# A change to a kernel

A Trainium2 kernel in Tile. Each change is traced through the code before it is run; then its result is given, and at the end why.

## The inputs

From the reference program:

~~~python
D_MODEL = 1024
BATCH = 1
SEQ = 256
DEPTH = 2
N_META = 16
HG_HEADS = 8
HG_DK = 128
HG_DV = D_MODEL // HG_HEADS
HG_DIM_K = HG_HEADS * HG_DK
HG_DIM_V = HG_HEADS * HG_DV
CHUNK = 16
PAD_FRONT = (-N_META) % CHUNK
CONV_DIM = D_MODEL
CONV_WIDTH = 31
D_FF = 2816
N_EXPERTS = 8
TOP_K = 2
D_FF_EXPERT = 3584
N_DENSE = (DEPTH + 1) // 2
N_MOE = DEPTH // 2
DN_ALPHA = (2 * DEPTH) ** 0.25
DN_BETA = (8 * DEPTH) ** -0.25
LN_EPS = 1e-5
RMS_EPS = 1e-6
OFF_Q = 0
OFF_F = OFF_Q + HG_DIM_K
OFF_I = OFF_F + HG_DIM_K
OFF_OG = OFF_I + HG_DIM_V
OFF_CV = OFF_OG + HG_DIM_V
OFF_CG = OFF_CV + CONV_DIM
OFF_GA = OFF_CG + CONV_DIM
OFF_GB = OFF_GA + D_MODEL
IN_COLS = OFF_GB + D_MODEL
kernel_name = "hgrn2_conformer_gated_moe_deepnorm"
~~~

The reference program's inputs, by name, type and shape:

~~~text
x: float32 [1, 256, 1024]
meta_tokens: float32 [16, 1024]
ln_in_g: float32 [1024]
ln_in_b: float32 [1024]
w_in: float32 [2, 1024, 8192]
lower_bounds: float32 [2, 1024]
hg_norm_g: float32 [2, 1024]
w_hg_out: float32 [2, 1024, 1024]
conv_w: float32 [2, 31, 1024]
conv_b: float32 [2, 1024]
conv_ln_g: float32 [2, 1024]
conv_ln_b: float32 [2, 1024]
w_conv_out: float32 [2, 1024, 1024]
w_out: float32 [2, 1024, 1024]
ln1_g: float32 [2, 1024]
ln1_b: float32 [2, 1024]
ffn_w_gate: float32 [1, 1024, 2816]
ffn_w_up: float32 [1, 1024, 2816]
ffn_w_down: float32 [1, 2816, 1024]
moe_router: float32 [1, 1024, 8]
moe_w_gate: float32 [1, 8, 1024, 3584]
moe_w_up: float32 [1, 8, 1024, 3584]
moe_w_down: float32 [1, 8, 3584, 1024]
ln2_g: float32 [2, 1024]
ln2_b: float32 [2, 1024]
~~~

## The kernel

This version passes the check below. Parts that the changes do not touch are left out, as marked.

~~~python
from contextlib import ExitStack
import concourse.bass as bass
import concourse.tile as tile
from concourse import mybir
from concourse.masks import make_identity
F32 = mybir.dt.float32
F32R = mybir.dt.float32r
I32 = mybir.dt.int32
U8 = mybir.dt.uint8
AF = mybir.ActivationFunctionType
ALU = mybir.AluOpType
AX = mybir.AxisListType
PSUM = bass.MemoryType.PSUM
P = 128
D = 1024
KB = D // P
NM = 16
S = 256
T = NM + S
NH = 8
TAPS = 31
PADL = TAPS - 1
FF = 2816
NE = 8
FFE = 3584
ALPHA = 4.0 ** 0.25
LN_EPS = 1e-5
# ... lines 28 to 33 stand in the diff
MID = 3
BP = (2, 3, 3, 4)
ORD = (0, 0), (0, 1), (1, 0)
FIRST = NE - 1
ORDER = [0, 2, 3, 4, 5, 6, 7]
WIDE = [0] * 21 + [1] * 21
G23, GSL, GW = (0, 4), (2, 3), (3, 1)
LATE = 3
CUT = 768
WARM = 22, 4, 11, 14, 13
VECS = ["lower_bounds", "hg_norm_g", "conv_b", "conv_ln_g", "conv_ln_b",
        "ln1_g", "ln1_b", "ln2_g", "ln2_b"]
def f32(ap):
    return ap.bitcast(F32)
class Halves:
    def __init__(self, tiles):
        self.t = tiles
    def blk(self, b, lo=0, hi=None):
        t = self.t[b // 4]
        return t[:, b % 4, lo:t.shape[2] if hi is None else hi]
# ... lines 54 to 65 left out
class Tables:
    LOG, SIG, SILU = "natural_log_exp_and_others", "sigmoid_and_others", "silu_and_others"
    SETS = {AF.Exp: (LOG,), AF.Ln: (LOG,), AF.Sigmoid: (SIG,), AF.Silu: (SILU,), AF.Tanh: (SILU, SIG)}
# ... lines 69 to 75 left out
    def activation(self, out, in_, func, **k):
        self.need(func)
        return self.eng.activation(out, in_, func, **k)
class Trunk:
    def __init__(self, ctx, tc, I, out):
        self.ctx, self.tc, self.nc, self.I, self.out = ctx, tc, tc.nc, I, out
# ... lines 82 to 85 left out
        self.hs = pool("halves", 17)
# ... lines 87 to 90 left out
        self.ps = pool("psum", 3, space=PSUM)
# ... lines 92 to 94 left out
        self.stream, self.fill, self.pend = [], [], []
        self.t_pe = self.t_dve = 0.0
        self.V = Priced(self.nc.vector, self)
        self.A = Tables(self.nc.scalar)
    def name(self, s="t"):
        self.n += 1
        return f"{s}{self.n}"
    def half(self, n, dt=F32, nm="hs", k=4):
        return self.hs.tile([P, k, n], dt, tag="hs", name=self.name(nm))
    def wide(self, n):
        return self.hs.tile([P, 4, n], F32, tag="wide", name=self.name("wide"), bufs=2)
    def halves(self, n, dt=F32, nm="hs"):
        return Halves([self.half(n, dt, nm), self.half(n, dt, nm)])
    def tmp(self, shape, dt=F32):
        return self.tp.tile(shape, dt, tag="tmp", name=self.name("tmp"))
    def mm(self, shape=(P, 512)):
        return self.ps.tile(list(shape), F32, tag="mm", name=self.name("mm"))
    def ca(self, shape=(P, 512)):
        return self.pc.tile(list(shape), F32, tag="ca", name=self.name("ca"))
    def st(self, shape=(P, 512)):
        return self.pst.tile(list(shape), F32, tag="st", name=self.name("st"))
    def warm(self, n):
        ps = self.ca((P, P))
        for _ in range(n):
# ... lines 119 to 121 left out
    def pump(self):
        for _ in range(1 if self.fill else 2):
            if self.stream:
                try:
                    next(self.stream[0])
                except StopIteration:
                    self.stream.pop(0)
        self.t_dve = max(self.t_dve, self.t_pe - 6.0)
        while self.fill and self.t_dve < self.t_pe - 2.0:
            try:
                next(self.fill[0])
            except StopIteration:
                self.fill.pop(0)
    def drain(self):
        while self.stream:
            try:
                next(self.stream[0])
            except StopIteration:
                self.stream.pop(0)
    def finish_fill(self):
        while self.fill:
            try:
                next(self.fill[0])
            except StopIteration:
                self.fill.pop(0)
    def flush(self):
        pend, self.pend = self.pend, []
        for f in pend:
            f()
    def split_half(self, hi, lo, src):
        self.A.activation(hi, src, AF.Copy, scale=0.5)
        self.V.scalar_tensor_tensor(lo, src, 0.5, f32(hi), op0=ALU.mult, op1=ALU.subtract)
    def split(self, hi, lo, src, eng=None):
        self.A.activation(hi, src, AF.Copy)
        (eng or self.V).tensor_tensor(lo, src, f32(hi), op=ALU.subtract)
    def plan(self):
        I = self.I
        u = []
        def piece(w, a, b, c0):
            u.append(w[a:b, c0:c0 + CW].rearrange("(k p) n -> p k n", p=P))
# ... lines 162 to 168 left out
        def layer(l):
            wi = I["w_in"][l]
            mat = {n: (wi, i * D) for i, n in enumerate(["Q", "F", "I", "OG", "CV", "CG", "GA", "GB"])}
            mat["CO"], mat["HO"], mat["WO"] = [(I[n][l], 0) for n in ("w_conv_out", "w_hg_out", "w_out")]
            at = lambda n, j: (mat[n][0], mat[n][1] + j * CW)
# ... lines 174 to 177 left out
            while order:
                if order[0] in (("CG", 0), ("CO", 0)):
                    both(at(*order.pop(0)), at(*order.pop(0)))
# ... lines 181 to 197 left out
    def load_ahead(self, upto):
        while len(self.loaded) < min(upto, len(self.units)):
            src = self.units[len(self.loaded)]
            src = src() if callable(src) else src
            if self.in_hs(len(self.loaded)):
                t = self.hs.tile([P, GR], F32, tag="hs", name=self.name("raw"))
# ... lines 204 to 220 left out
            hi = self.wp.tile([P, GR], F32R, tag="whi", name=self.name("whi"))
            lo = self.wp.tile([P, GR], F32R, tag="wlo", name=self.name("wlo"))
# ... lines 223 to 241 left out
    def take(self, n):
        i = self.used
        self.used += n
        self.prep(self.used)
        return [(hi[:, k, :], lo[:, k, :]) for hi, lo in self.ready[i:i + n] for k in range(hi.shape[1])]
    def gemm(self, x, lo, n, evac, psums=None, start=True, stop=True, kmap=None, kouter=False, before=None):
# ... lines 248 to 251 left out
        ps = psums or [self.mm((P, n)) for _ in range(2)]
        its = [(i, c) for i in range(k) for c in range(2)] if kouter else [(i, c) for c in range(2) for i in range(k)]
        for j, (i, c) in enumerate(its):
# ... lines 255 to 258 left out
            first, last = start and i == 0, stop and i == k - 1
# ... lines 260 to 271 left out
    def gemm_both(self, x, n, evacs, other, before=None):
        nc = self.nc
        ps = [[f((P, n)) for _ in range(2)] for f in (self.mm, other)]
        for i in range(KB):
# ... lines 276 to 280 left out
            for part, y in ORD:
                for u in range(2):
                    for c in range(2):
                        first, last = i == 0 and (part, y) == ORD[0], i == KB - 1 and (part, y) == ORD[2]
# ... lines 285 to 294 left out
    def consts(self):
        nc, cp, I = self.nc, self.cp, self.I
        self.ident = cp.tile([P, P], F32, name="ident")
# ... lines 298 to 306 left out
        nc.gpsimd.iota(a, pattern=[[1, P]], base=0, channel_multiplier=0)
        nc.gpsimd.iota(b, pattern=[[0, P]], base=0, channel_multiplier=1)
# ... lines 309 to 326 left out
    def params(self):
        nc, cp, I = self.nc, self.cp, self.I
        first = self.tmp([2 * KB, P])
        for i, nm in enumerate(("ln_in_g", "ln_in_b")):
            nc.scalar.dma_start(first[i * KB:(i + 1) * KB], I[nm].rearrange("(b p) -> b p", p=P))
        raw = self.hs.tile([P, 5, P], F32, tag="hs", name="params")
# ... lines 333 to 404 left out
        nc, I = self.nc, self.I
# ... lines 406 to 408 left out
            t = self.hs.tile([P, D], F32, tag="hs", name=self.name("xt"))
# ... lines 410 to 417 left out
        (last, _, k), (t0, _, _), (t1, _, _) = self.xt
# ... lines 419 to 425 left out
        self.A.activation(t0, t0, AF.Identity, scale=rs0, bias=nm)
# ... lines 427 to 430 left out
        pt = self.st()
# ... lines 432 to 451 left out
    def norm_sums(self, s, r, first, eng=None):
# ... lines 453 to 472 left out
        self.A.activation(v, v, AF.Ln, bias=self.eps[:, 0:1])
        self.A.activation(rs, v, AF.Exp, scale=-0.5)
# ... lines 475 to 481 left out
    def post_norm(self, r, s, g, b):
# ... lines 483 to 502 left out
        self.A.activation(v, v, AF.Ln, bias=self.eps[:, 0:1])
        self.A.activation(rs, v, AF.Exp, scale=-0.5)
        for i in range(1, ahead):
            shift(i)
        low = []
# ... lines 508 to 525 left out
        self.A.activation(r.blk(i), f32(h[0].blk(i)), AF.Copy, scale=ALPHA)
# ... lines 527 to 529 left out
        self.V.tensor_tensor(x, x, ps, op=ALU.add)
        if b < KB - 1:
            self.norm_sums(s, x, b == 0)
    def conv(self, l, u, ready, s, t0, n, out):
        nc = self.nc
        cw = self.cw[l]
        for j in range(4):
# ... lines 537 to 540 left out
            for tap in range(TAPS):
                for c in range(2):
                    b = 2 * j + c
                    src = u.blk(b, t0 + tap, t0 + tap + n)
# ... lines 545 to 555 left out
        for _ in range(2):
# ... lines 557 to 573 left out
    def forget(self, l, j, f, k):
        def evac(i, ps):
            ff, kk = f[:, (2 * j + i) % 4, :], k[:, (2 * j + i) % 4, :]
            self.A.activation(ff, ps, AF.Sigmoid)
            self.A.activation(kk, ps, AF.Sigmoid, scale=-1.0)
            if l:
                lb, om = self.lb[:, 2 * j + i:2 * j + i + 1], self.omlb[:, 2 * j + i:2 * j + i + 1]
                self.A.activation(ff, ff, AF.Identity, scale=om, bias=lb)
                self.A.activation(kk, kk, AF.Copy, scale=om)
        return evac
    def values(self, i, ps, j):
# ... lines 585 to 588 left out
        def turn():
            pt = self.ca()
            for b in range(2):
                nc.tensor.transpose(pt[:, b * P:(b + 1) * P], self.vals[i][:, b * P:(b + 1) * P], self.ident)
            self.A.activation(self.v[:, :, 2 * j + i, :], pt[:, :S].rearrange("p (b v) -> p b v", b=2), AF.Copy)
            if a == 3:
                self.pend.append(turn_tail)
# ... lines 596 to 600 left out
    def attention(self, hf, f, k, q):
# ... lines 602 to 604 left out
        banks = {}
# ... lines 606 to 609 left out
        def products(h, r=1):
            b = banks[h, r] = []
            p = self.ca()
            n = P - h if h >= 8 else P
            at = 0
            for w in (slice(0, P), slice(P, S)):
                d = p[:n, at:at + 2 * P].rearrange("p (a n) -> p a n", a=4)
                qw = runs(q, w, h, r)
                for i in range(4):
                    nc.tensor.matmul(d[:, i, :], k[:, i, w.start:w.start + n], qw[:, i], start=True, stop=True)
                at += 2 * P
                b.append(d)
                self.t_pe += 0.8
            if h <= 8:
                d = self.ca((P, 2 * NM))[:4 * NM]
                nc.tensor.matmul(d, kt.rearrange("p a t -> p (a t)"), runs(q, slice(S, T), h, r), start=True, stop=True)
                b.append(d.rearrange("p (a n) -> p a n", a=4))
                self.t_pe += 0.2
# ... lines 628 to 642 left out
        def join(h):
            def parts(x):
# ... lines 645 to 649 left out
            last = lambda x: x[:, :, h - 1:h] if h <= 8 else x[:, :, :, h - 1:h]
            (fl, fr), (kl, _), (_, qr) = parts(f), parts(k), parts(q)
            fl, fr = last(fl), last(fr)
# ... lines 653 to 675 left out
        hs = (1, 2, 4, 8, 16, 32, 64)
        even, odd = [lambda x, r=r: x.rearrange("p a (m r) -> p a m r", r=2)[:, :, :, r] for r in range(2)]
        def times(x, y):
            V.tensor_tensor(x, x, y, op=ALU.mult)
# ... lines 680 to 730 left out
    def mixer(self, l, h, before=None, residual=None):
# ... lines 732 to 742 left out
        sg = {}
# ... lines 744 to 827 left out
    def ffn(self, h):
# ... lines 829 to 832 left out
        hid = Halves(gh), Halves(gl)
# ... lines 834 to 867 left out
    def spread_rows(self, *names):
# ... lines 869 to 874 left out
        def part(r, dst):
# ... lines 876 to 881 left out
    def router_weights(self):
# ... lines 883 to 887 left out
        part = cp.tile([P, 2, NE], F32, name="rwp")
# ... lines 889 to 898 left out
        res += [self.hs.tile([P, D], F32, tag="wide", name=self.name("res"), bufs=2) for _ in range(2)]
# ... lines 900 to 908 left out
    def out_proj1(self, mx, res):
        nc = self.nc
        st = self.cp.tile([P, 2, 4, 6], F32, name="st1")
        lt = [self.st((P, NE)) for _ in range(2)]
        self.logit = self.cp.tile([P, 2, NE], F32, name="logit")
        def logits(j):
            pt = self.ca((P, 2, 2, P))
            for i in range(2):
                for tt in range(2):
                    k = 2 * j + i
                    nc.tensor.transpose(pt[:, i, tt, :], res[tt][:, k * P:(k + 1) * P], self.ident)
            t = self.tmp([P, 2, S])
            self.A.activation(t, pt.rearrange("p i t n -> p i (t n)"), AF.Copy)
            def f():
                for i in range(2):
                    k = 2 * j + i
                    for tt in range(2):
                        nc.tensor.matmul(lt[tt], t[:, i, tt * P:(tt + 1) * P], self.rw[:, 0, k, :], start=k == 0, stop=k == KB - 1)
            return f
        late = []
        for j in range(4):
            w = self.take(2)
            ps = [self.mm((P, CW)) for _ in range(2)]
            def products(k, tt):
                a = mx[0].blk(k, tt * P, (tt + 1) * P), mx[1].blk(k, tt * P, (tt + 1) * P)
                nc.tensor.matmul(ps[tt], a[0], w[k][0], start=k == 0, stop=False)
                nc.tensor.matmul(ps[tt], a[0], w[k][1], start=False, stop=False)
                nc.tensor.matmul(ps[tt], a[1], w[k][0], start=False, stop=k == KB - 1)
            if j == 0:
                for k in range(KB):
                    for tt in range(2):
                        products(k, tt)
            for tt in range(2):
                for k in range(KB if j else 0):
                    products(k, tt)
                v = res[tt][:, j * CW:(j + 1) * CW]
                nc.vector.tensor_tensor(v, ps[tt], v, op=ALU.add)
                nc.vector.bn_stats(st[:, tt, j, :], v)
                if tt == 0:
                    self.flush()
                    self.prep(self.used + SPLIT - 2)
                    if j:
                        late.append(logits(j - 1))
                elif late:
                    late.pop()()
# ... lines 954 to 957 left out
        for tt in range(2):
            nc.vector.bn_aggr(mv[:, tt], st[:, tt].rearrange("p c s -> p (c s)"))
        self.A.activation(rs, mv[:, :, 1], AF.Ln, bias=self.eps[:, 0:1])
        self.A.activation(rs, rs, AF.Exp, scale=-0.5)
# ... lines 962 to 965 left out
        w, z = slice(0, CUT), slice(CUT, D)
        def centre(tt, c):
            v.scalar_tensor_tensor(res[tt][:, c], res[tt][:, c], mv[:, tt, 0:1], g[:, c], op0=ALU.subtract, op1=ALU.mult)
        def scale(tt, c):
            v.scalar_tensor_tensor(res[tt][:, c], res[tt][:, c], rs[:, tt:tt + 1], b[:, c], op0=ALU.mult, op1=ALU.add)
# ... lines 971 to 973 left out
        centre(1, slice(0, D))
# ... lines 975 to 977 left out
        nc.gpsimd.tensor_tensor(res[0][:, w], res[0][:, w], b[:, w], op=ALU.add)
        for tt in range(2):
            lg = self.logit[:, tt]
            v.scalar_tensor_tensor(lg, lt[tt], rs[:, tt:tt + 1], self.rsum[:, 1], op0=ALU.mult, op1=ALU.add)
            v.scalar_tensor_tensor(lg, self.rsum[:, 0], nm[:, tt:tt + 1], lg, op0=ALU.mult, op1=ALU.add)
        self.affine = [lambda: scale(1, slice(0, D)), lambda: (centre(0, z), scale(0, z))]
        return res
    def moe_consts(self):
        nc, cp, I = self.nc, self.cp, self.I
        self.iota = cp.tile([P, 2 * P], F32, name="iota")
        nc.gpsimd.iota(self.iota, pattern=[[1, 2 * P]], base=0, channel_multiplier=0, allow_small_or_imprecise_dtypes=True)
        self.fold = cp.tile([P, SLIM], F32, name="fold")
        for i in range(2):
            nc.vector.tensor_copy(self.fold[i * SLIM:(i + 1) * SLIM], self.ident[i * SLIM:(i + 1) * SLIM, i * SLIM:(i + 1) * SLIM])
        self.count_all, self.count_before = [cp.tile([P, P], F32R, name=nm) for nm in ("count_all", "count_before")]
        t = self.tmp([P, P])
# ... lines 994 to 1002 left out
        self.rt = cp.tile([P, KB, NE], F32, name="rt")
        nc.gpsimd.dma_start(self.rt, I["moe_router"][0].rearrange("(k p) e -> p k e", p=P))
    def rank(self, out, x):
        v = self.nc.vector
        n = x.shape[1]
        sh = [P, n, NE, NE]
        gt, eq = self.tmp(sh), self.tmp(sh)
        xj, xe = x[:, :, None, :].to_broadcast(sh), x[:, :, :, None].to_broadcast(sh)
        v.tensor_tensor(eq, xj, xe, op=ALU.is_equal)
        v.tensor_tensor(gt, xj, xe, op=ALU.is_gt)
        v.tensor_tensor(eq, eq, self.tie[:, None].to_broadcast(sh), op=ALU.mult)
        v.tensor_tensor(gt, gt, eq, op=ALU.add)
        v.tensor_reduce(out, gt, axis=AX.X, op=ALU.add)
    def route(self):
        nc, cp = self.nc, self.cp
        v = nc.vector
        small = lambda nm, sh, dt=F32: cp.tile(sh, dt, name=nm)
# ... lines 1020 to 1022 left out
        nt, pp = self.st((P, 1, NE)), self.ca((P, 2, NE))
# ... lines 1024 to 1030 left out
        key, self.key = small("key", [P, 2, NE]), small("keyp", [P, 2, NE])
        v.scalar_tensor_tensor(key, pp, 1.0, f32(sel), op0=ALU.add, op1=ALU.mult)
        v.tensor_scalar(key, key, -1.0, None, op0=ALU.add)
        cnt = small("cnt", [P, 1, NE])
        at = small("at", [P, NE, NE])
        def sorted_by_count(out, x):
            n = x.shape[1]
            t = self.tmp([P, n, NE, NE])
            v.tensor_tensor(t, at[:, None].to_broadcast([P, n, NE, NE]), x[:, :, None, :].to_broadcast([P, n, NE, NE]),
                            op=ALU.mult)
            v.tensor_reduce(out, t, axis=AX.X, op=ALU.add)
        by, er = small("by", [P, 1, NE]), small("er", [P, 1, NE])
        ei, n = small("ei", [P, 2, NE]), small("ein", [P, 2, NE], I32)
        self.index, self.expert, self.count = n[:, 0], {}, n[:, 1]
        def ranks():
            v.tensor_copy(cnt, nt)
            v.tensor_copy(by, cnt)
            v.memset(by[:, :, FIRST:FIRST + 1], 2.0 * S)
            self.rank(er, by)
        def experts():
            v.tensor_tensor(at, er.to_broadcast([P, NE, NE]), self.iota[:, :NE, None].to_broadcast([P, NE, NE]), op=ALU.is_equal)
            sorted_by_count(ei[:, 0:1], self.iota[:, None, :NE])
            sorted_by_count(ei[:, 1:2], cnt)
            v.tensor_copy(n, ei)
        order = [ranks, experts, lambda: sorted_by_count(self.key, key), lambda: self.overflow(ei[:, 1])]
        exps, rest = self.gates(lg, f32(sel), sorted_by_count)
        self.exps, self.late = exps, [*order, rest]
# ... lines 1058 to 1069 stand in the diff
        mx, ex, sm = small("mx", [P, 2]), small("ex", [P, 2, NE]), small("sm", [P, 2])
        self.gate = small("gatep", [P, 2, NE])
        def exps():
            v.tensor_reduce(mx, lg, axis=AX.X, op=ALU.max)
            v.tensor_tensor(ex, lg, mx[:, :, None].to_broadcast([P, 2, NE]), op=ALU.subtract)
            self.A.activation(ex, ex, AF.Exp)
            self.A.need(AF.Silu)
        def rest():
            v.tensor_tensor(ex, ex, sel, op=ALU.mult)
            v.tensor_reduce(sm, ex, axis=AX.X, op=ALU.add)
            v.reciprocal(sm, sm)
            v.tensor_tensor(ex, ex, sm[:, :, None].to_broadcast([P, 2, NE]), op=ALU.mult)
            sorted_by_count(self.gate, ex)
# ... lines 1083 to 1090 left out
    def moe_units(self, seq):
        I = self.I
        def piece(kind, p, g, h):
            e = self.expert_of(p)
            e = bass.ds(e, 1) if p else slice(e, e + 1)
            if kind == "d":
                r = (4 * g + h) * P
                src = I["moe_w_down"][0, e, r:r + P, :]
            else:
                src = I["moe_w_gate" if kind == "g" else "moe_w_up"][0, e, 2 * h * P:(2 * h + 2) * P, g * 512:(g + 1) * 512]
            return src.rearrange("e (k p) n -> p (e k) n", p=P)
        return [lambda a=(kind, p, g, h): piece(*a) for kind, p, g in seq for h in range(4)]
    @staticmethod
    def moe_seq(positions, wide=(), last=None):
        extra = [(kind, 1, g) for g in range(G) for kind in "gud"]
        wide = list(wide)
        seq = []
        for p in positions:
            for g in range(G):
                seq += [("g", p, g), ("u", p, g)]
                if g and (p != last or g < G - LATE):
                    seq.append(("d", p, g - 1))
                for _ in range(wide.pop(0) if wide else 0):
                    seq.append(extra.pop(0))
            seq += [("d", p, g) for g in range(G - 1 if p != last else G - LATE - 1, G)]
        return seq
# ... lines 1117 to 1126 stand in the diff
        n = len(ps)
        per = D // (n * P)
        xs, box = {}, {"left": KB}
        def slice_(k):
            def f():
                if k % per == 0:
                    xs[k // per] = self.hs.tile([P, per, n, P], F32R, tag="hs", name=self.name("xg"))
                oh = box["oh"]
                pt = self.ca((P, n, 2, SLIM))
                for part in range(2):
                    for tt in range(2):
                        nc.tensor.matmul(pt[:, :, part, :], self.parts[part][tt][:, k * P:(k + 1) * P],
                                         oh[:, tt], start=tt == 0, stop=tt == 1)
                dst = xs[k // per][:, k % per].rearrange("p n (a s) -> p n a s", a=2)
                def evac():
                    box["left"] -= 1
                    if k % 2:
                        self.A.activation(dst, pt, AF.Copy)
                    else:
                        nc.vector.tensor_copy(dst, pt)
                self.pend.append(evac)
                if now:
                    self.flush()
            return f
        for i, p in enumerate(ps):
            self.x[p] = [lambda k, i=i: xs[k // per][:, k % per, i, :], box, i]
        todo = [lambda: box.update(oh=self.one_hot(ps, key, SLIM))] + [slice_(k) for k in range(KB)]
# ... lines 1154 to 1156 left out
        else:
            self.tasks += todo
    def gather(self, ps, key, width, now=False, first=None):
        nc = self.nc
        n = len(ps) * width
        per = D // width
        xs, box = {}, {"left": KB}
        def tiles():
            box["oh"] = self.one_hot(ps, key, width)
            for p in ps:
                for part in range(2):
                    for j in range(KB // per):
                        xs[p, part, j] = self.hs.tile([P, per, width], F32R, tag="hs", name=self.name("xg"))
            if first:
                first()
        def slice_(kk, part):
            def f():
                src, oh = self.parts[part], box["oh"]
                pt = self.ca((P, 2, len(ps), width))
                for i in range(2):
                    k = 2 * kk + i
                    for tt in range(2):
                        nc.tensor.matmul(pt[:, i], src[tt][:, k * P:(k + 1) * P], oh[:, tt], start=tt == 0, stop=tt == 1)
                def evac():
                    box["left"] -= 1
                    for i, p in enumerate(ps):
                        dst = xs[p, part, 2 * kk // per][:, 2 * kk % per:2 * kk % per + 2, :]
                        if part:
                            self.A.activation(dst, pt[:, :, i], AF.Copy)
                        else:
                            nc.vector.tensor_copy(dst, pt[:, :, i])
                self.pend.append(evac)
                if now:
                    self.flush()
            return f
        for i, p in enumerate(ps):
            self.x[p] = [[lambda k, part=part, p=p: xs[p, part, k // per][:, k % per, :] for part in range(2)], box, i]
        todo = [tiles] + [slice_(kk, part) for part in range(2) for kk in range(4)]
        if now:
            for f in todo:
# ... lines 1197 to 1268 stand in the diff
        for s, y in zip(self.sum, ys):
            for c in range(2):
                w = s[:, c * 512:(c + 1) * 512]
                if g == 0:
                    self.A.activation(w, y[c], AF.Copy)
                else:
                    self.nc.vector.tensor_tensor(w, w, y[c], op=ALU.add)
# ... lines 1276 to 1316 stand in the diff
            return
        s = self.sg[p]
        def turn():
            pt = self.ca((P, 2, 4, SLIM))
            for j, x in enumerate((s, t)):
                for i in range(4):
# ... lines 1323 to 1329 stand in the diff
                self.hid[p, g] = fs
            self.pend.append(act)
        self.pend2.append(turn)
    def turned(self, oh, i, m, keep=False):
        x = f32(oh[:, :, i])
        box = []
        if oh.shape[3] == SLIM:
            t = self.tmp([P, 2, 2, SLIM])
            self.nc.vector.tensor_copy(t, x[:, :, None, :].to_broadcast([P, 2, 2, SLIM]))
            x = t.rearrange("p t a s -> p t (a s)")
        def turn():
            box.append(self.four(F32R)[:, :m * 2 * P].rearrange("p (m t s) -> p m t s", m=m, t=2) if keep else
                       self.tmp([P, m, 2, P], F32R))
            pt = self.ca((P, m, 2, P))
            for j in range(m):
                for tt in range(2):
                    self.nc.tensor.transpose(pt[:, j, tt, :], x[:, tt, j * P:(j + 1) * P], self.ident)
            self.pend.append(lambda: self.A.activation(box[0], pt, AF.Copy))
        return box, turn
    def turn_ahead(self, p):
        _, box, i = self.x[p]
        self.ot[p], turn = self.turned(box["oh"], i, 1, True)
        self.tasks.append(turn)
    def finish(self, p):
        nc = self.nc
        ys = self.y.pop(p)
        _, box, i = self.x[p]
        oh = box["oh"]
        width = oh.shape[3]
        parts = []
        for y in ys:
            yh, yl = [self.hs.tile([P, D], F32R, tag="hs", name=self.name("ys")) if self.y_hs or len(ys) == 2 else self.four(F32R)
                      for _ in range(2)]
            for c in range(2):
                w = slice(c * 512, (c + 1) * 512)
                self.split(yh[:, w], yl[:, w], y[c])
            parts.append((yh, yl))
        m = len(ys)
        if p in self.ot:
            ot, todo = self.ot.pop(p), []
        else:
            ot, turn = self.turned(oh, i, m)
            todo = [turn]
        def back(tt, c):
            def f():
                w = slice(c * 512, (c + 1) * 512)
                z = self.ca((P, 512))
                k = 0
                for j in range(m):
                    for part in parts[j]:
                        nc.tensor.matmul(z, ot[0][:, j, tt, :], part[:, w], start=k == 0, stop=k == 2 * m - 1)
                        k += 1
                a = self.acc[tt][:, w]
                self.pend.append(lambda: nc.vector.scalar_tensor_tensor(a, z, self.gate[:, tt, p:p + 1], a,
                                                                        op0=ALU.mult, op1=ALU.add))
            return f
        work = todo + [back(tt, c) for tt in range(2) for c in range(2)]
        self.tasks = self.tasks + work if p == 1 else work + self.tasks
    def second(self):
        late, self.pend2 = self.pend2, []
# ... lines 1390 to 1395 stand in the diff
            while self.x[p][1]["left"]:
                if self.pend:
                    self.flush()
                else:
                    self.tasks.pop(0)()
            self.moe_item(kind, p, g, p in wide, p in slim)
            self.second()
            for i in range(4 if n < ahead else 1):
                if self.tasks:
                    if i:
                        self.flush()
                    self.tasks.pop(0)()
                    if n < ahead:
                        self.flush()
        while self.pend or self.pend2 or self.tasks:
            self.flush()
            self.second()
            if self.tasks:
                self.tasks.pop(0)()
    def moe(self, ht):
        nc = self.nc
        self.x, self.y, self.hid, self.sg, self.tasks, self.pend2, self.acc = {}, {}, {}, {}, [], [], ht
        late = []
        self.prep(self.used + SPLIT, late)
        key = self.route()
        slim = range(4, NE)
        seq = self.moe_seq(ORDER, WIDE, ORDER[-1])
        hh, hl = [[self.hs.tile([P, D], F32R, tag="hs", name=self.name("hp")) for _ in range(2)] for _ in range(2)]
        self.A.activation(hh[1], ht[1], AF.Copy)
        w, z = slice(0, CUT), slice(CUT, D)
        def rest():
            self.A.activation(hh[0][:, w], ht[0][:, w], AF.Copy)
            self.affine[1]()
            self.A.activation(hh[0][:, z], ht[0][:, z], AF.Copy)
            low = lambda eng, tt, c: eng.tensor_tensor(hl[tt][:, c], ht[tt][:, c], f32(hh[tt][:, c]), op=ALU.subtract)
            low(nc.vector, 1, slice(0, D))
            low(nc.gpsimd, 0, w)
            low(nc.vector, 0, z)
            self.exps()
            for f in late:
                f()
        self.parts = hh, hl
        self.gather([0], key, CAP, True, rest)
        self.tasks += [lambda tt=tt: self.A.activation(ht[tt], ht[tt], AF.Copy, scale=ALPHA) for tt in range(2)]
        self.ot, self.y_hs = {}, False
        self.units += self.moe_units(seq[21:])
# ... lines 1442 to 1448 stand in the diff
        self.last_stats(ht)
    def moe_rest(self, ht):
        nc = self.nc
        self.sum, self.sg, self.x, self.y = None, {}, {}, {}
# ... lines 1453 to 1459 stand in the diff
                        self.y_hs = p > 2
                        n = nc.values_load(self.count[0:1, p:p + 1], min_val=0, max_val=S)
# ... lines 1462 to 1468 stand in the diff
                            self.gather_slim([p], key2, now=True)
                            self.moe_run(seq, {}, slim=[p])
            self.A.need(AF.Ln)
            self.last_stats(ht)
        with self.tc.manual_schedule():
            self.last_norm(ht)
    def last_stats(self, r):
        for tt in range(2):
            for c in range(2):
                self.nc.vector.bn_stats(self.stats[:, tt, c], r[tt][:, c * 512:(c + 1) * 512])
    def last_norm(self, r):
        nc, V = self.nc, self.nc.vector
        mv, rs, nm = self.moments
        g, b = self.gb["ln2_g"], self.gb["ln2_b"]
        for tt in range(2):
            V.bn_aggr(mv[:, tt], self.stats[:, tt, 0:2].rearrange("p c s -> p (c s)"))
        self.A.activation(rs, mv[:, :, 1], AF.Ln, bias=self.eps[:, 0:1])
        self.A.activation(rs, rs, AF.Exp, scale=-0.5)
        w, z = slice(0, CUT), slice(CUT, D)
        for tt in range(2):
# ... lines 1489 to 1494 left out
            nc.gpsimd.tensor_tensor(r[tt][:, z], r[tt][:, z], b[:, z], op=ALU.add)
            V.scalar_tensor_tensor(r[tt][:, w], r[tt][:, w], rs[:, tt:tt + 1], b[:, w], op0=ALU.mult, op1=ALU.add)
            nc.sync.dma_start(out[:, w], r[tt][:, w])
            nc.sync.dma_start(out[:, z], r[tt][:, z])
    def setup(self):
        for _ in range(3):
# ... lines 1501 to 1506 left out
        for _ in range(4):
            yield
        total()
    def run(self):
# ... lines 1511 to 1519 left out
        with self.tc.manual_schedule():
# ... lines 1521 to 1533 left out
            def before(i):
                if i + 2 <= KB:
                    block(i + 2)
            self.stream.append(self.setup())
# ... lines 1538 to 1544 left out
        self.mp = self.ctx.enter_context(self.tc.tile_pool(name="moe", bufs=2))
# ... lines 1546 to 1556 left out
def kernel(**inputs):
# ... lines 1558 to 1562 left out
    for name in _INS:
        a = np.ascontiguousarray(inputs[name])
        arrays[f"in_{name}_dram"] = a
        aps[name] = nc.dram_tensor(f"in_{name}_dram", a.shape, mybir.dt.from_np(a.dtype), kind="ExternalInput").ap()
    out = nc.dram_tensor("out_0_dram", (1, S, D), F32, kind="ExternalOutput").ap()
# ... lines 1568 to 1571 left out
~~~

## The check

Each version is built for the chip and then run in the instruction-level simulator with its race detector on. The run must end, and the outputs must be finite and agree with the reference within bounds. A version can fail by a data race, a semaphore race, a deadlock, NaN or inf, wrong values, a read of memory that it has not written, or a refusal by the build. The simulator fills memory that was never written with NaN and refuses most reads of bytes that still belong to an earlier tile. Tile gives a tile its slot at its first write; tiles of one tag take their slots in the order in which the code first writes them, while other ready work may be reordered; a deadlock over slots is found when the kernel is built. The race detector takes semaphore waits and drains, with what follows from them, as order. Queue order serves between TensorE's matmuls and transposes, except in the row-tile case below; on another engine it does not order a compute instruction's write after an earlier compute instruction's read, whatever the distance. It also counts as data races, when nothing orders them, two engines on one PSUM bank and 32-partition quadrant, reads included; two matmuls from different row tiles of one tiling mode into one bank and quadrant; and two Pool instructions in which different Q7 cores both read or both write the same 16 partitions, the cores being counted from each operand's start partition. A wait on an engine's compute instruction covers its earlier compute instructions. Most reads of SBUF or PSUM bytes last written under another tensor's name are refused, padding included.

## Change 1, to the kernel above

~~~diff
--- before.py
+++ after.py
@@ -28,6 +28,7 @@
 RMS_EPS = 1e-6
 G = FFE // 512
 CW, CAP, SLIM, GR = 256, 128, 64, 1024
+FULL, SECOND = CAP + SLIM, "second"
 RAW, SPLIT, DENSE = 6, 6, 244
 AHEAD, EXTRA, END = DENSE + 6, 6, 340
 PIECES = DENSE + 8 * 12 * G
@@ -1058,12 +1059,12 @@
         return key[:, :, FIRST:FIRST + 1]
     def overflow(self, count):
         v = self.nc.vector
-        t = self.tmp([P, 3])
+        t = self.tmp([P, 4])
         self.over = self.cp.tile([P, 1], I32, name="over")
-        for j, (p, cap) in enumerate(((0, CAP), (2, CAP), (4, SLIM))):
+        for j, (p, cap) in enumerate(((0, CAP), (1, FULL), (2, CAP), (4, SLIM))):
             v.tensor_scalar(t[:, j:j + 1], count[:, p:p + 1], -float(cap), 0.0, op0=ALU.add, op1=ALU.max)
-        v.tensor_tensor(t[:, 0:1], t[:, 0:1], t[:, 1:2], op=ALU.add)
-        v.tensor_tensor(self.over, t[:, 0:1], t[:, 2:3], op=ALU.add)
+        v.tensor_tensor(t[:, 0:2], t[:, 0:2], t[:, 2:4], op=ALU.add)
+        v.tensor_tensor(self.over, t[:, 0:1], t[:, 1:2], op=ALU.add)
     def gates(self, lg, sel, sorted_by_count):
         nc, v = self.nc, self.nc.vector
         small = lambda nm, sh: self.cp.tile(sh, F32, name=nm)
@@ -1117,10 +1118,12 @@
     def one_hot(self, ps, key, width):
         n = len(ps)
         oh = self.mp.tile([P, 2, n, width], F32R, tag="oh", name=self.name("oh"), bufs=3)
-        sh = [P, n, width]
+        parts = [(0, FULL, 0), (FULL, width, CAP)] if width > CAP else [(0, width, 0)]
         for tt in range(2):
-            self.nc.vector.tensor_tensor(oh[:, tt], self.iota[:, None, :width].to_broadcast(sh),
-                                         key[:, tt, ps[0]:ps[-1] + 1, None].to_broadcast(sh), op=ALU.is_equal)
+            for a, b, c in parts:
+                sh = [P, n, b - a]
+                self.nc.vector.tensor_tensor(oh[:, tt, :, a:b], self.iota[:, None, c:c + b - a].to_broadcast(sh),
+                                             key[:, tt, ps[0]:ps[-1] + 1, None].to_broadcast(sh), op=ALU.is_equal)
         return oh
     def gather_slim(self, ps, key, now=False):
         nc = self.nc
@@ -1197,72 +1200,94 @@
                 f()
         else:
             self.tasks += todo
+    def gather_lanes(self, p, key):
+        nc = self.nc
+        xs, box = {}, {"left": KB}
+        def tiles():
+            box["oh"] = self.one_hot([p], key, 2 * CAP)
+            for part in (0, 1, SECOND):
+                xs[part] = self.hs.tile([P, KB, P], F32R, tag="hs", name=self.name("xg"))
+        def slice_(kk, part):
+            def f():
+                src, oh = self.parts[part], box["oh"]
+                pt = self.ca((P, 2, 2 * CAP))
+                for i in range(2):
+                    k = 2 * kk + i
+                    for tt in range(2):
+                        nc.tensor.matmul(pt[:, i], src[tt][:, k * P:(k + 1) * P], oh[:, tt, 0], start=tt == 0, stop=tt == 1)
+                def evac():
+                    box["left"] -= 1
+                    b = slice(2 * kk, 2 * kk + 2)
+                    a = slice(part * SLIM, (part + 1) * SLIM)
+                    for dst, v in ((xs[part][:, b], pt[:, :, :CAP]), (xs[SECOND][:, b, a], pt[:, :, CAP:FULL])):
+                        if part:
+                            self.A.activation(dst, v, AF.Copy)
+                        else:
+                            nc.vector.tensor_copy(dst, v)
+                self.pend.append(evac)
+            return f
+        self.x[p] = [[lambda k, part=part: xs[part][:, k, :] for part in range(2)], box, 0]
+        self.x[SECOND] = [lambda k: xs[SECOND][:, k, :], box, 0]
+        self.tasks += [tiles] + [slice_(kk, part) for part in range(2) for kk in range(4)]
     def moe_item(self, kind, p, g, wide, slim):
         nc = self.nc
+        lanes = [(p, False), (SECOND, True)] if wide else [(p, slim)]
         if kind == "d" and wide:
             self.y[p] = [[self.ca((P, 512)) for _ in range(2)], [self.mm((P, 512)) for _ in range(2)]]
         elif kind == "d" and g == 0:
             self.y[p] = [[self.st((P, 512)) for _ in range(2)]]
-        while kind == "d" and (p, g) not in self.hid:
+        while kind == "d" and any((q, g) not in self.hid for q, _ in lanes):
             self.flush()
             self.second()
         if kind != "d":
-            x = self.x[p][0]
-            banks = [self.mm((P, 512)) for _ in range(2 if wide else 1)]
-        if kind == "d":
-            f = self.hid.pop((p, g))
+            banks = [self.mm((P, 512)) for _ in lanes]
+        else:
+            hid = [self.hid.pop((q, g)) for q, _ in lanes]
         near = kind == "d" and p != NE - 1 and g == G - 2 and not wide
         for h in range(4):
-            w = self.take(1)
+            (whi, wlo), *more = self.take(1)
             if kind == "d":
-                whi, wlo = w[0]
-                for j, y in enumerate(self.y[p]):
-                    for c in range(2):
-                        cc = slice(c * 512, (c + 1) * 512)
-                        if slim:
-                            nc.tensor.matmul(y[c], f[:, h], whi[:, cc], start=h + g == 0, stop=False)
-                            nc.tensor.matmul(y[c], f[:, h], wlo[:, cc], start=False, stop=h == 3 and g == G - 1)
-                            continue
-                        a, b = [x[:, h, j * P:(j + 1) * P] for x in f]
-                        first, last = h == 0 and (wide or g == 0), h == 3 and (wide or g == G - 1)
-                        nc.tensor.matmul(y[c], a, whi[:, cc], start=first, stop=False)
-                        nc.tensor.matmul(y[c], a, wlo[:, cc], start=False, stop=False)
-                        nc.tensor.matmul(y[c], b, whi[:, cc], start=False, stop=last)
+                first, last = h == 0 and (wide or g == 0), h == 3 and (wide or g == G - 1)
+                for c in range(2):
+                    cc = slice(c * 512, (c + 1) * 512)
+                    high, low = [], []
+                    for (_, thin), y, f in zip(lanes, self.y[p], hid):
+                        high += [(y[c], f[:, h])] if thin else [(y[c], f[0][:, h]), (y[c], f[1][:, h])]
+                        low += [(y[c], f[:, h] if thin else f[0][:, h])]
+                    self.products(high, low, whi[:, cc], wlo[:, cc], first, last)
             else:
-                for j in range(4 if wide else 1):
-                    for i, (whi, wlo) in enumerate(w):
-                        first, last = h == 0 and i == 0, h == 3 and i == 1
-                        if slim:
-                            nc.tensor.matmul(banks[0], x(2 * h + i), whi, start=first, stop=False)
-                            nc.tensor.matmul(banks[0], x(2 * h + i), wlo, start=False, stop=last)
-                            continue
-                        a, b = x[0](2 * h + i), x[1](2 * h + i)
-                        if wide:
-                            dst = banks[j // 2][:, (j % 2) * CW:(j % 2 + 1) * CW]
-                            cc = slice(j * P, (j + 1) * P)
-                            first = first and j % 2 == 0
-                            nc.tensor.matmul(dst, whi[:, cc], a, start=first, stop=False, skip_group_check=True)
-                            nc.tensor.matmul(dst, whi[:, cc], b, start=False, stop=False, skip_group_check=True)
-                            nc.tensor.matmul(dst, wlo[:, cc], a, start=False, stop=last, skip_group_check=True)
-                        else:
-                            nc.tensor.matmul(banks[0], a, whi, start=first, stop=False)
-                            nc.tensor.matmul(banks[0], b, whi, start=False, stop=False)
-                            nc.tensor.matmul(banks[0], a, wlo, start=False, stop=last)
+                for i, (whi, wlo) in enumerate([(whi, wlo), *more]):
+                    high, low = [], []
+                    for (q, thin), d in zip(lanes, banks):
+                        x, k = self.x[q][0], 2 * h + i
+                        high += [(d, x(k))] if thin else [(d, x[0](k)), (d, x[1](k))]
+                        low += [(d, x(k) if thin else x[0](k))]
+                    self.products(high, low, whi, wlo, h == 0 and i == 0, h == 3 and i == 1)
             if h in ((0, 2) if near else (1,)):
                 self.flush()
             if near and h == 1:
                 self.second()
             self.prep(self.used + SPLIT - 1)
-        if slim and kind != "d":
-            self.pend.append(lambda: self.fold_parts(kind, p, g, banks[0]))
-        elif kind == "g":
-            self.pend.append(lambda: self.silu(p, g, banks))
-        elif kind == "u":
-            self.pend.append(lambda: self.times(p, g, banks, wide))
-        elif wide:
-            self.pend.append(lambda: self.gain(p, g, self.y[p]))
-        elif g == G - 1:
-            self.pend.append(lambda: self.finish(p))
+        if kind == "d":
+            if wide:
+                self.pend.append(lambda: self.gain(p, g, self.y[p]))
+            elif g == G - 1:
+                self.pend.append(lambda: self.finish(p))
+            return
+        for (q, thin), d in zip(lanes, banks):
+            if thin:
+                self.pend.append(lambda q=q, d=d: self.fold_parts(kind, q, g, d))
+            elif kind == "g":
+                self.pend.append(lambda q=q, d=d: self.silu(q, g, d))
+            else:
+                self.pend.append(lambda q=q, d=d: self.times(q, g, d))
+    def products(self, high, low, whi, wlo, first, last):
+        seen = []
+        for d, x in high:
+            self.nc.tensor.matmul(d, x, whi, start=first and not any(d is e for e in seen), stop=False)
+            seen.append(d)
+        for d, x in low:
+            self.nc.tensor.matmul(d, x, wlo, start=False, stop=last)
     def gain(self, p, g, ys):
         if g == 0:
             self.sum = [self.four(F32) for _ in ys]
@@ -1276,41 +1301,38 @@
         if g == G - 1:
             self.y[p] = [[s[:, c * 512:(c + 1) * 512] for c in range(2)] for s in self.sum]
             self.finish(p)
-    def silu(self, p, g, banks):
-        t = self.four(F32) if len(banks) == 2 else self.tmp([P, 512])
-        for i, b in enumerate(banks):
-            self.A.activation(t[:, i * 512:(i + 1) * 512], b, AF.Silu)
+    def silu(self, p, g, bank):
+        t = self.lane_tmp(p)
+        self.A.activation(t, bank, AF.Silu)
         self.sg[p] = t
+    def lane_tmp(self, p):
+        if p == SECOND:
+            t, self.shared = self.shared, None
+            return t[:, 512:]
+        if not (p == 1 and self.lanes):
+            return self.tmp([P, 512])
+        self.shared = self.four(F32)
+        return self.shared[:, :512]
     def four(self, dt):
         return self.mp.tile([P, D], dt, tag="four", name=self.name("four"), bufs=6)
-    def times(self, p, g, banks, wide):
-        nc = self.nc
-        if wide:
-            f = self.four(F32)
-            for i, b in enumerate(banks):
-                nc.vector.tensor_tensor(f[:, i * 512:(i + 1) * 512], self.sg[p][:, i * 512:(i + 1) * 512], b, op=ALU.mult)
-            fh, fl = [self.hs.tile([P, 4, CW], F32R, tag="hs", name=self.name("fw")) for _ in range(2)]
+    def times(self, p, g, bank):
+        nc = self.nc
+        f = self.lane_tmp(p)
+        nc.vector.tensor_tensor(f, self.sg[p], bank, op=ALU.mult)
+        fs = self.hs.tile([P, 2, 4, P], F32R, tag="hs", name=self.name("fs"))
+        fh, fl = fs[:, 0], fs[:, 1]
+        def turn():
+            pt = self.ca((P, 4, P))
+            for i in range(4):
+                nc.tensor.transpose(pt[:, i, :], f[:, i * P:(i + 1) * P], self.ident)
             def split():
-                self.split(fh, fl, f.rearrange("p (b n) -> p b n", b=4))
+                self.split(fh, fl, pt)
                 self.hid[p, g] = fh, fl
-            self.pend2.append(split)
-        else:
-            f = self.tmp([P, 512])
-            nc.vector.tensor_tensor(f, self.sg[p], banks[0], op=ALU.mult)
-            fs = self.hs.tile([P, 2, 4, P], F32R, tag="hs", name=self.name("fs"))
-            fh, fl = fs[:, 0], fs[:, 1]
-            def turn():
-                pt = self.ca((P, 4, P))
-                for i in range(4):
-                    nc.tensor.transpose(pt[:, i, :], f[:, i * P:(i + 1) * P], self.ident)
-                def split():
-                    self.split(fh, fl, pt)
-                    self.hid[p, g] = fh, fl
-                self.pend.append(split)
-            self.pend2.append(turn)
+            self.pend.append(split)
+        self.pend2.append(turn)
     def fold_parts(self, kind, p, g, bank):
         nc = self.nc
-        t = self.tmp([P, 512])
+        t = self.lane_tmp(p)
         self.A.activation(t, bank, AF.Copy)
         if kind == "g":
             self.sg[p] = t
@@ -1323,7 +1345,7 @@
                     nc.tensor.matmul(pt[:, j, i, :], x[:, i * P:(i + 1) * P], self.fold, start=True, stop=True)
             def act():
                 a, f = self.tmp([P, 4, SLIM]), self.tmp([P, 4, SLIM])
-                fs = self.tmp([P, 4, P], F32R)
+                fs = self.hs.tile([P, 4, P], F32R, tag="hs", name=self.name("fs")) if p == SECOND else self.tmp([P, 4, P], F32R)
                 self.A.activation(a, pt[:, 0], AF.Silu)
                 nc.vector.tensor_tensor(f, a, pt[:, 1], op=ALU.mult)
                 self.split(fs[:, :, :SLIM], fs[:, :, SLIM:], f)
@@ -1390,6 +1412,7 @@
         for f in late:
             f()
     def moe_run(self, seq, start, ahead=0, wide=(), slim=()):
+        self.lanes = bool(wide)
         for n, (kind, p, g) in enumerate(seq):
             if kind == "g" and (p, g) in start:
                 start[p, g]()
@@ -1442,7 +1465,7 @@
         self.tasks += self.late
         self.moe_run(seq, {G23: lambda: self.gather([2, 3], self.key, CAP),
                            GSL: lambda: self.gather_slim(slim, self.key),
-                           GW: lambda: self.gather([1], self.key, 2 * CAP),
+                           GW: lambda: self.gather_lanes(1, self.key),
                            (7, 1): lambda: self.spread_rows("ln2_g", "ln2_b"),
                            (7, 4): lambda: self.turn_ahead(7)}, 2, [1], slim)
         self.A.need(AF.Ln)
@@ -1453,7 +1476,7 @@
         over = nc.values_load(self.over[0:1, 0:1], min_val=0, max_val=S)
         with self.tc.If(over > 0):
             key2 = self.cp.tile([P, 2, NE], F32, name="key2")
-            for ps, cap in (((0,), CAP), ((2, 3), CAP), ((4, 5, 6, 7), SLIM)):
+            for ps, cap in (((0,), CAP), ((1,), FULL), ((2, 3), CAP), ((4, 5, 6, 7), SLIM)):
                 nc.vector.tensor_scalar(key2, self.key, -float(cap), None, op0=ALU.add)
                 with ExitStack() as inner:
                     for p in ps:
@@ -1462,7 +1485,7 @@
                         inner.enter_context(self.tc.If(n > cap))
                         seq = self.moe_seq([p])
                         self.units += self.moe_units(seq)
-                        if cap == CAP:
+                        if cap >= CAP:
                             self.gather([p], key2, CAP, now=True)
                             self.moe_run(seq, {})
                         else:
~~~

### Trace

1. Hunks in order.
 - Constants: `FULL = 192`, `SECOND = "second"`.
 - `overflow`: `t` grows to `[P, 4]`, a term for position 1 joins, and the sum is regrouped.
 - `one_hot`: at width 256 the columns are written in two pieces.
 - New `gather_lanes`: three `hs` tiles, `ca` banks, one `oh` tile, and new `self.x[SECOND]`.
 - `moe_item`: two lanes for position 1, with `mm` and `ca` banks, calling new `products`.
 - `silu`, `times`, `fold_parts`: temporaries come from `lane_tmp`, using tags `four` and `tmp`.
 - `act`: `fs` of SECOND moves to tag `hs`.
 - `moe_run` sets `self.lanes`; `GW` calls `gather_lanes`.
 - `moe_rest`: a pass for `(1,)` with cap 192, and test `cap >= CAP`.

2. `overflow`. The four pairs write `t[:, 0]` to `t[:, 3]`, so all four columns are written. `t[:, 0:2] += t[:, 2:4]` adds in place at identical addresses, then `over = t0 + t1`. All four terms count once.

3. `one_hot`, width 256, n=1. Piece (0,192,0) compares with iota 0..191; piece (192,256,128) with iota 128..191. Widths 192 and 64 fill all 256 columns, and `self.iota` has 256. Columns 128..191 and 192..255 are equal. Widths 128 and 64 give the single old piece.

4. `gather_lanes`. Are all bytes of the three tiles written?
 - For kk=0, part 0, `pt` is 2 x 256 fp32 = 2 KiB, one bank. DVE writes `xs[0][:, 0:2]` and `xs[SECOND][:, 0:2, 0:64]`.
 - kk=3 reaches blocks 6 and 7. Part 1 writes `xs[1]` and columns 64..127 of SECOND on ACT.
 - Everything is covered. Columns 192..255 of `pt` are written and not read.
 - `left` starts at 8, and 2 x 4 evacuations bring it to 0. Both `x[1]` and `x[SECOND]` use this box, so the wait on `self.x[p][1]["left"]` for p=1 covers SECOND too.
 - Two groups share a bank, but i=0 finishes before i=1 starts, so the cleared bits harm nothing: the Trainium skill's PSUM page says `first_mm` clears bits and not data.

5. `hs` demand. The old gather took per=4, hence 2 tiles x 2 parts = 4 tiles; the new one takes 3, each 1024 fp32 = 4 KiB. The old `times` held two `fw` tiles; now there is one `fs` per lane, again two. The final `ys` still takes four. Demand does not rise.

6. `moe_item`, kind g, p=1. `lanes` is [(1, False), (SECOND, True)] and there are two `mm` banks of three, as before. `take(1)` gives two pairs, and `[(whi, wlo), *more]` is built before the loop rebinds the names. At h=0, i=0:
 - `high` = (d1, hi), (d1, lo), (d2, packed). `start` is True, False, True, since `d is e` compares the same tile object.
 - `low` = (d1, hi), (d2, packed), stop False. At h=3, i=1, stop is True for both.
 - k runs 0..7. The non-wide cases give the old three products and the slim case the old two.

7. Kind d. `self.y[1]` is [[ca, ca], [mm, mm]], and `hid` lists lane 1 as `(fh, fl)` and SECOND as one tile. `f[0][:, h]` is [P, 128] out of `fs[:, 0]`, and `f[:, h]` is [P, 128]. Moving width is 512, one bank. For wide, start is at h=0 and stop at h=3 for every g; `gain` adds to `sum`. Non-wide start `h == 0 and g == 0` equals the old one.

8. Do closures or the shared buffer go wrong? `q=q, d=d` are bound; `kind` and `g` are the call's own arguments. `pend` holds silu(1), then fold_parts(SECOND). The first sets `self.shared = self.four(F32)` and uses columns 0..511; the second takes 512..1023 and clears it. For u, times(1) creates another, then fold_parts(SECOND) takes its half. No other call with p=1 or SECOND comes between these adjacent entries, and other positions return a `tmp` without touching `shared`. Each g/u pair uses two `four` tiles, as before.

9. Is there a new slot cycle in `ca`? Lane 1's old path had no turn; now two turns exist.
 - The sequence at p=4 is ... d(4,0), u(1,0), g(4,2), u(4,2), d(4,1), d(1,0).
 - At h=1 of g(4,2), flush moves both turns to `pend2`; after the item, `second()` writes two `ca` banks, and one task may write a third.
 - The bank count of pool `pc` is in left-out lines. Even with fewer slots, the evacuations are queued in the turns' order and each needs only its own finished transposes, so no evacuation waits on a later PE write.
 - At d(1,0) the hidden tiles exist, from the flush in u(4,2). The two y banks may wait for the evacuation of turn 4, which reads only PE work issued earlier. In `pend`, `gain` stands before any evacuation added by the following `second()`. That closes the cycle question on printed lines.

10. `tmp` pressure. When `act` of SECOND runs, about `fs(4,1)` and `sg(4,2)` are held, plus its `a` and `f`: four. The slim `act` itself takes a, f and fs: three. The new case likely stays within the tag; SECOND's `t` and `fs` are outside this tag.

11. Values of the second lane. Gather packs 64 tokens' high parts beside their low parts. `self.fold` sums the halves for gate and up. `fs` stores the split hidden values likewise, so y rows 0..63 are the high part and 64..127 the low part. In `finish`, width is 256, so `turned` takes `x[:, tt, 128:256]`, whose halves duplicate slots 128..191. The back product sums both rows. `ot` is [P, 2, 2, P], 512 fp32, and its `pt` fills one bank. This is right up to 192 tokens.

12. Beyond 192: `key2 = key - 192`, then `gather([1], key2, CAP)` covers 192..319, past the 256 tokens possible. `moe_run(seq, {})` sets `lanes` False, so p=1 uses `tmp` and `wide` is false. `y` comes from `st` and `finish(1)` runs at g=6. `ot` has no entry 1, so it turns afresh. `expert_of` and the prefetch bounds are left out; the printed call has the form used for the other positions.

13. Operands. `split(fh, fl, pt)` reads one PSUM input on each of ACT and DVE. `fs` goes out as F32R to SBUF, and no Pool compute instruction is added. The two engines reading `pt` do so in sequence, since the subtraction needs `hi` from the activation.

14. Weighing. No fault was found. The riskiest access is the read of `xs[SECOND]`, written in two halves by two engines; `box["left"]` and the slice `part * SLIM` close it. What remains are the unseen pool sizes and the extra If branch. The forecast is a pass.

Verdict before the run: it passes the check (chance of passing: 84 in 100).

### Result

The version deadlocked.

~~~text
DeadlockException: Deadlock detected!
Tile four4385_21223 (needed by I-20043, BassTileConditionalBlock from kernel.py::1477) is waiting for a slot of tag 'four' of pool 'moe' (bufs=6); only 2 of that tag's slots are held (by four3794_19069, four3795_19071), but this control-flow block can't start until as many are free as its body uses.
If the tiles on a line above must be live at the same time, raise bufs= for their tag or give some of them another tag.
  line 1591, in kernel: with tile.TileContext(nc) as tc:
~~~

## Trying a fix

The message says the `If` block of line 1477, `over > 0`, cannot start: its body wants more free `four` slots than the 4 left beside `four3794_19069` and `four3795_19071`. Those two are likely the `ln2_g` and `ln2_b` rows that `spread_rows` makes at (7, 1); `last_norm` reads them after the block. Inside it, `finish` takes `yh` and `yl` from `four` unless `y_hs`, which is `p > 2`. Positions 0 and 2 took 2 + 2 = 4, an exact fit. The added `((1,), FULL)` brings 2 more: 6 against 4, likely counted over the whole body. A repair must return the body to four such tiles. Sending position 1's pair to `hs`, as position 3's identical pass does, needs no larger pool.

~~~diff
--- before.py
+++ after.py
@@ -1481,5 +1481,5 @@
                 with ExitStack() as inner:
                     for p in ps:
-                        self.y_hs = p > 2
+                        self.y_hs = p not in (0, 2)
                         n = nc.values_load(self.count[0:1, p:p + 1], min_val=0, max_val=S)
                         inner.enter_context(self.tc.If(n > cap))
~~~

The body again asks for four `four` tiles, from positions 0 and 2, beside the two held: 6 of 6. Position 1 now loads `hs` with two 4 KiB tiles, just as position 3 does with the same `gather` and unwide `moe_run`, so the 17 slots should serve. The risk is a fault in the simulated run that the build stop hid, such as a race or wrong values in the packed lane; the trace's checks there look sound. Chance of passing: 84 in 100.

The patched version passed the check.

The run confirms that sending position 1's pair to `hs` lets the build finish; the patched version was not run on a chip. That cures the fault for the check and gives up no part of the change, only two `hs` slots in that pass. Naming the held tiles as the `ln2` rows was a guess at left-out lines, which the run does not test. The try's sentence that a repair "must return the body to four such tiles" is too strict: the message also offers a larger `bufs=`, with which the body could keep its six if SBUF had room for it; that was not run.

## Why change 1 failed

The rule that decides the case comes from the message: a conditional block starts only when as many slots of a tag are free as its body uses. Adding up the body's tiles over all positions, although their passes run one after another, is inferred from the code; it fits the `four` counts of the three versions shown. It does not hold as a plain sum for every tag: the body of the passing kernel makes seven `oh` tiles, one for each of positions 0 and 2 to 7, with `bufs=3`.

The line `self.y_hs = p > 2` also stood in the passing kernel. What protected it there was that position 1 had no overflow pass.

On a chip. The build stops while the instructions are being ordered, so no program exists and nothing reaches a chip.

The trace in hindsight. Step 12 reached the right pass and even called `finish(1)`, but it followed tokens, lanes, the turn and `st` only. It never evaluated `self.y_hs = p > 2` for p=1, and it closed on the call having "the form used for the other positions". That form splits by position: 0 and 2 use `four`, 3 and above use `hs`.

Step 5 counted `hs` for the main run and step 8 counted `four` for the lanes ("as before"); neither counted the tiles of the conditional body. Step 14 then left only unseen pool sizes and the If branch in doubt, though this tag's size is printed: `bufs=6` in `four`.

Two tiles for each of `finish(0)`, `finish(1)` and `finish(2)` make six, the whole tag, so a single `four` tile held from before the block would already be too many. That left no margin and should have raised the suspicion.

To carry over. When a change adds a pass inside a Tile `If`, evaluate every position-dependent flag for the new position and add up, per pool tag, the tiles its whole enclosing block uses. Compare that sum with `bufs` less what earlier code may still hold. A larger sum is a reason to look closer and not yet proof of a deadlock: the body of the passing kernel makes seven `oh` tiles with `bufs=3`.
